# Transformer layer with convolution, stick-breaking attention and a gated feed-forward network

A Trainium2 kernel in Tile, and a series of changes to it. Each change is traced through the code, then its result is given.

The kernel runs one layer over 2048 rows in four groups of 512: input projection, a 31-tap convolution, stick-breaking attention, output projection, and a gated feed-forward part built from sums of weight and activation blocks. Generators such as `inproj`, `taps` and `attn` are interleaved by `PLAN`, and `need` makes one wait until another has recorded its piece in `done`. Operands are split into a high and a low part on ScalarE with VectorE or GpSimd, TensorE accumulates the products in PSUM, and DRAM tiles carry q, k, v and intermediate sums between phases. In attention each trip runs `scores` for one unit and `values` for the unit before it, so the two phases overlap. Tracked tile dependencies and slot releases order the engines, while `in_order` and `keep_in_program_order` add scheduling edges.

## The inputs

The reference program's inputs, by name, type and shape:

~~~text
x: float32 [1, 2048, 1024]
g_pre_mix: float32 [1, 1024]
w_in: float32 [1, 1024, 2560]
conv_w: float32 [1, 31, 1, 512]
conv_b: float32 [1, 512]
conv_ln_g: float32 [1, 512]
conv_ln_b: float32 [1, 512]
attn_norm_g: float32 [1, 8, 64]
w_out: float32 [1, 1024, 1024]
g_post_mix: float32 [1, 1024]
g_pre_ffn: float32 [1, 1024]
w_gate: float32 [1, 1024, 2816]
w_up: float32 [1, 1024, 2816]
w_down: float32 [1, 2816, 1024]
g_post_ffn: float32 [1, 1024]
~~~

## The kernel

This version passes the check below. Parts that the changes do not touch are left out, as marked.

~~~python
from contextlib import ExitStack
import heapq
from itertools import cycle
import concourse.bass as bass
import concourse.tile as tile
from concourse import mybir
from concourse.masks import make_identity
from concourse._compat import with_exitstack
F32 = mybir.dt.float32
F32R = mybir.dt.float32r
BF16 = mybir.dt.bfloat16
AF = mybir.ActivationFunctionType
ALU = mybir.AluOpType
AX = mybir.AxisListType
PSUM = bass.MemoryType.PSUM
DRAM = bass.MemoryType.DRAM
P = 128
S = 2048
D = 1024
KT = D // P
CH = 512
CB = CH // P
NH = 8
DH = 64
FF = 2816
NF = FF // P
G = 512
NG = S // G
TT = G // P
CW = 31
PAD = CW - 1
EPS = 1e-6
NEG = -1e30
NOM = 4
NA = 6
PLAN = (
    ("prep", 0, 6, ("scaled", 0, 0, 0)),
    ("in", 0, 110, ("stats", 1, 8, 1), ("turned", 1, 15, 1)),
# ... lines 39 to 64 left out
ATTN = ((46, 0.0), (850, 1.0))
TAPS = ((30, 0.0), (130, 0.168), (170, 0.25), (280, 0.418), (320, 0.5), (460, 0.668), (500, 0.75), (800, 0.918), (860, 1.0))
SUMS = ((330, 0.0), (900, 1.0))
def at(line, pos):
    for (x0, y0), (x1, y1) in zip(line, line[1:]):
        if pos < x1:
            return y0 + (y1 - y0) * max(pos - x0, 0) / (x1 - x0)
    return line[-1][1]
LAG = 4
TAPLAG = 8
FOLD = 3
BACK = 5
class Side:
    def __init__(self, gen, scale=1.0, makes=()):
        self.gen = gen
        self.makes = set(makes)
        self.scale = scale
        self.pos = 0.0
        self.wait = None
        self.over = False
    def step(self):
        if self.over or (self.wait is not None and not self.wait()):
            return False
# ... lines 88 to 98 left out
    def reach(self, pos):
        while self.pos < pos and self.step():
            pass
# ... lines 102 to 114 left out
RATE, ISSUE, AHEAD, LAND = 350.0, 450.0, 700.0, 5000.0
LINK = {("DVE", "PE"): 57, ("PE", "Activation"): 70, ("Activation", "DVE"): 33, ("Activation", "PE"): 54,
# ... lines 117 to 119 left out
HOP = 60.0
FLIGHT = 8
ROUNDS = 12
OVER = (("attn", "late"), ("mixed", "ffnt"), ("psum", "fpsum"))
def size_of(dt):
    return 2 if "bfloat16" in str(dt) else 4
def place(a):
    s = str(getattr(a.bass_ap.tensor, "space", DRAM)).split(".")[-1]
    return bass.MemoryType.PSUM if s == bass.MemoryType.PSUM else "SB" if s in ("SB", bass.MemoryType.SB) else bass.MemoryType.DRAM
def width(a):
    n = 1
    for _, c in a.ap[1:]:
        n *= int(c)
    return n
# ... lines 134 to 152 left out
def meet(a, b):
    return a[0] < b[1] and b[0] < a[1] and any(x < w and y < z for x, z in a[2] for y, w in b[2])
def holds(a, b):
    return (len(a[2]) == 1 and a[0] <= b[0] and b[1] <= a[1]
            and all(a[2][0][0] <= x and y <= a[2][0][1] for x, y in b[2]))
def cost(i, kind, eng, ins, outs):
    n = width(outs[0])
    if kind == "InstMatmult":
# ... lines 161 to 191 left out
class Op:
    def __init__(self, n, ins, eng, dma, busy, late, size):
        self.n, self.ins, self.eng, self.dma = n, ins, eng, dma
        self.busy, self.late, self.size = busy, late, size
        self.after, self.behind, self.tiles = set(), set(), set()
class Graph:
# ... lines 198 to 242 left out
    def pool(self, x):
        return self.root[x].tag.split("_")[-2]
    def roots(self, x):
        us = set(self.users[x])
        return [n for n in self.users[x] if not (self.ops[n].after | self.ops[n].behind) & us]
# ... lines 248 to 290 left out
        def wake(tag):
            if free[tag] and nxt[tag] < len(self.order[tag]):
                for m in parked.pop(self.order[tag][nxt[tag]], ()):
                    heapq.heappush(ready[ops[m].eng], (prio[m], m))
                    look.add(ops[m].eng)
# ... lines 296 to 371 left out
    def backward(self, start, stop, came):
        N = len(self.ops)
# ... lines 374 to 387 left out
        return [-end[N - 1 - n] for n in range(N)]
    def arrange(self):
        best = last = self.forward(self.ops, range(len(self.ops)))
        for _ in range(ROUNDS):
            last = self.forward(self.ops, self.backward(*last))
            if max(last[1]) < max(best[1]):
                best = last
        self.start = best[0]
ONLY = mybir.DependencyInfo(mybir.DependencyClass.NoSync, mybir.DependencyReason.SCHED_ONLY)
HELD = mybir.DependencyInfo(mybir.DependencyClass.Sync, mybir.DependencyReason.ANTI)
def in_order(tc, g, later):
    prev = {}
    for o in sorted(g.ops, key=lambda o: g.start[o.n]):
        if o.eng in prev:
            tc.add_manual_dep(o.ins, prev[o.eng].ins.name, ONLY)
        prev[o.eng] = o
    ends = {}
    for tag, names in g.order.items():
        d = ends[tag] = {}
        for m in (m for x in names for m in g.roots(x)):
            e = g.ops[m].eng
            if e not in d or g.start[d[e]] < g.start[m]:
                d[e] = m
    for i in later:
        for a in i.outs:
            t = a.bass_ap.tensor if hasattr(a, "bass_ap") else None
            if not hasattr(t, "tag_meta") or t.name in g.root or t.tag not in ends or place(a) == bass.MemoryType.DRAM:
                continue
            for e, m in ends[t.tag].items():
                tc.add_manual_dep(i, g.ops[m].ins.name, ONLY if e == str(i.engine).split(".")[-1] else HELD)
@with_exitstack
def layer_kernel(ctx: ExitStack, tc: tile.TileContext, x, xT, g_pre_mix, w_in, conv_w, conv_b, ln_g, ln_b,
                 attn_g, w_out, g_post_mix, g_pre_ffn, w_gate, w_up, w_down, g_post_ffn, out):
    nc = tc.nc
    cp = ctx.enter_context(tc.tile_pool(name="consts", bufs=1))
    dp = ctx.enter_context(tc.tile_pool(name="scratch", bufs=1, space=DRAM))
    cc = ctx.enter_context(tc.tile_pool(name="mixconsts", bufs=1))
    sp = ctx.enter_context(tc.tile_pool(name="small", bufs=2))
    wp = ctx.enter_context(tc.tile_pool(name="weights", bufs=2))
    rp = ctx.enter_context(tc.tile_pool(name="rows", bufs=3))
    mm = ctx.enter_context(tc.tile_pool(name="mm", bufs=2, space=PSUM))
    idr = cp.tile([P, P], F32R, name="idr")
    id32 = idr.bitcast(F32)
    nhalf = cp.tile([P, 8], F32, name="nhalf")
    nc.gpsimd.memset(nhalf, -0.5)
    rstd1 = cp.tile([P, S // P], F32, name="rstd1")
    rstd2 = cp.tile([P, S // P], F32, name="rstd2")
    hd = [dp.tile([P, D], F32, name=f"hd{t}") for t in range(S // P)]
    waiting = []
    def const(pool, name, src, shape):
        t = pool.tile(shape, F32, name=name)
        waiting.append((t, src))
        return t
    def load_consts(n):
        for t, src in waiting[:n]:
            nc.sync.dma_start(t, src)
        del waiting[:n]
    gpm = const(cp, "gpm", g_pre_mix, [P, KT])
    def bank(name):
        return mm.tile([P, G], F32, tag="mm", name=name)
    def ev(name, dt=F32, n=G):
        return rp.tile([P, n], dt, tag="ev", name=name, bufs=4)
    def row(name):
        return rp.tile([P, D], F32, tag="row", name=name, bufs=4)
    def gain(src):
        t = rp.tile([P, D], F32, tag="gain", name="gain", bufs=1)
        nc.sync.dma_start(t, src.partition_broadcast(P))
        return t
    def rstd_of(dst, ss, n, tag="ms", bufs=4):
        w = dst.shape[-1]
        m = sp.tile([P, 8], F32, tag=tag, name=tag, bufs=bufs)
        nc.gpsimd.tensor_scalar(m[:, 0:w], ss, 1.0 / n, EPS, ALU.mult, ALU.add)
        nc.gpsimd.tensor_tensor(dst, m[:, 0:w], nhalf[:, 0:w], ALU.pow)
    def rms_of(dst, src, junk=None):
        ss = sp.tile([P, 1], F32, tag="ss", name="ss", bufs=4)
        nc.scalar.activation(ev("junk", BF16, D) if junk is None else junk, src, AF.Square, accum_out=ss)
        rstd_of(dst, ss, D)
    kept = {}
    def load_w(w):
        src, n = w
        H = wp.tile([P, D], F32R, tag="wH", name="wH", bufs=3)
        L = wp.tile([P, D], F32R, tag="wL", name="wL", bufs=3)
        key = id(src), n
        raw = wp.tile([P, D], F32, tag="raw", name="raw")
# ... lines 472 to 477 left out
        kept[key] = dp.tile([P, D], F32, name=f"wL_{len(kept)}")
        nc.sync.dma_start(kept[key], L.bitcast(F32))
        return H, L
    def half_w(w):
        src, n = w
        r = wp.tile([P, D], F32, tag="raw", name="raw")
        H = wp.tile([P, D], F32R, tag="wH", name="wH", bufs=3)
        L = wp.tile([P, D], F32R, tag="wL", name="wL", bufs=3)
# ... lines 486 to 490 left out
        def __init__(self, srcs, ahead=2, load=load_w):
            self.srcs = list(srcs)
            self.load = load
            self.tiles = []
            self.n = 0
            self.ahead = ahead
        def next(self):
            while len(self.tiles) < min(self.n + 1 + self.ahead, len(self.srcs)):
                self.tiles.append(self.load(self.srcs[len(self.tiles)]))
            self.n += 1
            return self.tiles[self.n - 1]
    def split(ps, H, L):
        nc.scalar.activation(H, ps, AF.Copy)
        nc.vector.tensor_tensor(L, ps, H.bitcast(F32), ALU.subtract)
# ... lines 505 to 513 left out
    def to_col(rows, k, Hs, Ls, g, banks=bank):
        ps = banks("tps")
        for t in range(TT):
            nc.tensor.transpose(ps[:, t * P:(t + 1) * P], rows[t][:, k * P:(k + 1) * P], id32)
        H = Hs[k // 4][:, k % 4, :]
        nc.scalar.activation(H, ps, AF.Copy, scale=g[:, k:k + 1])
        nc.vector.scalar_tensor_tensor(Ls[k // 4][:, k % 4, :], ps, g[:, k:k + 1], H.bitcast(F32), ALU.mult,
                                       ALU.subtract)
    A = ExitStack()
    M = ExitStack()
    edge = ctx.enter_context(tc.tile_pool(name="edge", bufs=1, side="right"))
    nc.gpsimd.memset(edge.tile([P, 56], F32, name="edge"), 0.0)
    cm = M.enter_context(tc.tile_pool(name="mixed", bufs=1, side="right"))
    xp = ctx.enter_context(tc.tile_pool(name="acts", bufs=1))
    C = ExitStack()
    fup = C.enter_context(tc.tile_pool(name="sums", bufs=1))
    vp = C.enter_context(tc.tile_pool(name="conv", bufs=1))
    ap = A.enter_context(tc.tile_pool(name="attn", bufs=2))
    pp = A.enter_context(tc.tile_pool(name="psum", bufs=2, space=PSUM))
    cw = const(cc, "cw", conv_w, [P, CB, CW])
    small4 = cc.tile([P, 4, CB], F32, name="small4")
    cb_, ag, lng, lnb = (small4[:, i, :] for i in range(4))
    waiting += [(cb_, conv_b), (ag, attn_g)]
    waiting += [(v, w.rearrange("(c p) -> p c", p=P)) for v, w in ((lng, ln_g), (lnb, ln_b))]
    gpf = const(cc, "gpf", g_pre_ffn, [P, KT])
    ident = ev("ident")[:, 0:P]
    make_identity(nc, ident)
    nc.vector.tensor_copy(idr, ident)
    msk = cc.tile([P, P], F32, name="msk")
    nc.gpsimd.memset(msk, NEG)
    nc.gpsimd.affine_select(msk, msk, pattern=[[1, P]], compare_op=ALU.is_ge, fill=0.0, base=0,
                            channel_multiplier=-1)
    one = cc.tile([P, 1], F32, name="one")
    nc.gpsimd.memset(one, 1.0)
    gl = []
    for c in range(CB):
        t = vp.tile([P, PAD + G], F32, name=f"glu{c}")
        nc.gpsimd.memset(t[:, 0:PAD], 0.0)
        gl.append(t)
    qd = {}
    kd = {}
    vd = {}
    for g in range(NG):
        for h in range(NH):
            qd[h, g] = dp.tile([2, DH, G], F32R, name=f"qd{h}_{g}")
            kd[h, g] = dp.tile([P, G], F32R, name=f"kd{h}_{g}")
        for p in range(CB):
            vd[p, g] = dp.tile([P, 2, G], F32R, name=f"vd{p}_{g}")
    done = set()
    class need:
        def __init__(self, *what):
            self.what = what
        def __call__(self):
            return all(w in done for w in self.what)
        def lacks(self):
            return {w[0] for w in self.what if w not in done}
    xs = {}
    rows = {}
    def scaled(T):
        r = row("xrow")
        nc.sync.dma_start(r, x[T * P:(T + 1) * P, :])
        rs = sp.tile([P, 1], F32, tag="rs", name="rs", bufs=4)
        rms_of(rs, r)
        nc.vector.tensor_scalar(r, r, rs, None, ALU.mult)
        rows[T] = r
    rbs = {}
    def stats(T):
        r = row("xrow")
        nc.sync.dma_start(r, x[T * P:(T + 1) * P, :])
        rms_of(rstd1[:, T:T + 1], r, r)
        done.add(("stats", T))
    def turned(T):
        g, kp = divmod(T, TT)
        if kp == 0:
# ... lines 588 to 592 left out
            rb = fup.tile([P, G], F32, tag="rb", name="rb")
# ... lines 594 to 600 left out
    def hscaled(T):
        assert ("h", T) in done
        r = row("hrow")
        nc.sync.dma_start(r, hd[T])
        nc.vector.tensor_scalar(r, r, rstd2[:, T:T + 1], None, ALU.mult)
        rows["h", T] = r
    def cols(rs, tiles, g, banks=bank):
        for k in range(KT):
            to_col(rs, k, *tiles, g, banks)
            yield 1
    def prep(g):
        xs[g] = xtiles()
        if g == 0:
            idle = cycle(("z", "at"))
            yield from cols([rows[t] for t in range(TT)], xs[g], gpm,
                            lambda name: pp.tile([P, G], F32, tag=next(idle), name=name))
            return
        Hs, Ls = xs[g]
        for k in range(KT):
            r = rows["x", g * TT + k // 2][:, k % 2, :]
            H = Hs[k // 4][:, k % 4, :]
# ... lines 622 to 625 left out
    def xtiles():
        Hs, Ls = [], []
        for hf in range(2):
            H = xp.tile([P, 4, G], F32R, tag="xH", name="xH", bufs=2)
            L = xp.tile([P, 4, G], F32R, tag="xL", name="xL", bufs=2)
            Hs.append(H)
            Ls.append(L)
        return Hs, Ls
    base = {"val": 0, "gate": CB, "q": 2 * CB, "k": 3 * CB, "v": 4 * CB}
    def inproj(g, order):
        Hs, Ls = xs[g]
        aH = [lambda k: Hs[k // 4][:, k % 4, :]]
        aL = [lambda k: Ls[k // 4][:, k % 4, :]]
        wts = Weights([(w_in, base[kind] + c) for kind, c in order])
        sg = None
        later = None
        for kind, c in order:
            ps = bank("inps")
            dense([ps], *wts.next(), aH, aL)
            if later is not None:
                later()
                later = None
            if kind == "gate":
                sg = ev("sg")
                nc.scalar.activation(sg, ps, AF.Sigmoid)
            elif kind == "val":
                if g > 0:
                    yield need(("taps", g - 1, c))
                    nc.gpsimd.tensor_copy(gl[c][:, 0:PAD], gl[c][:, G:G + PAD])
                nc.vector.tensor_tensor(gl[c][:, PAD:PAD + G], ps, sg, ALU.mult)
            elif kind == "v":
                vs = ev("vs")
                nc.scalar.activation(vs, ps, AF.Copy)
                def later(c=c, vs=vs):
                    pt = bank("vps").rearrange("p (t h d) -> p t h d", t=TT, h=2)
                    for t in range(TT):
                        nc.tensor.transpose(pt[:, t, :, :].rearrange("p h d -> p (h d)"), vs[:, t * P:(t + 1) * P],
                                            id32)
                    for h in range(2):
                        vt = ev("vt", F32R)
                        v4 = vt.rearrange("p (t l d) -> p t l d", t=TT, l=2)
                        split(pt[:, :, h, :], v4[:, :, 0, :], v4[:, :, 1, :])
                        nc.sync.dma_start(vd[c, g][:, h, :].bitcast(F32), vt.bitcast(F32))
                    done.add(("v", g, c))
            else:
                H = ev("qkH", F32R)
                L = ev("qkL", F32R)
                split(ps, H, L)
                for h in range(2):
                    hp = slice(h * DH, (h + 1) * DH)
                    if kind == "q":
                        dsts = (qd[2 * c + h, g][0], qd[2 * c + h, g][1])
                    else:
                        dsts = (kd[2 * c + h, g][0:DH, :], kd[2 * c + h, g][DH:P, :])
                    nc.sync.dma_start(dsts[0].bitcast(F32), H[hp, :].bitcast(F32))
                    nc.sync.dma_start(dsts[1].bitcast(F32), L[hp, :].bitcast(F32))
            if kind != "v":
                done.add((kind, g, c))
# ... lines 684 to 687 left out
    def taps(g):
        acc = conv[g] = vp.tile([P, CB, G], F32, tag="acc", name="acc", bufs=2)
        for c in range(CB):
            yield need(("val", g, c))
            a = pp.tile([P, G], F32, tag="cv", name="cv", bufs=1)
# ... lines 693 to 702 left out
    def convnorm(g, acc):
        for t in range(TT):
            ts_ = slice(t * P, (t + 1) * P)
            ps = pp.tile([P, G], F32, tag="cv", name="lps", bufs=1).rearrange("p (c t) -> p c t", c=CB)
# ... lines 707 to 710 left out
            st = sp.tile([P, 6], F32, tag="st", name="st")
            nc.vector.bn_stats(st, ps.rearrange("p c t -> p (c t)"))
            mv = sp.tile([P, 3], F32, tag="mv", name="mv")
# ... lines 714 to 718 left out
        for c in range(CB):
            ps = pp.tile([P, G], F32, tag="cv", name="cps", bufs=1)
# ... lines 721 to 730 left out
    def xtile():
        return [xp.tile([P, 4, G], F32R, tag=tag, name=tag, bufs=2) for tag in ("xH", "xL")]
    def mixed(g, part, tiles=xtile):
        yield need(("attn" if part else "conv", g))
        H, L = mc[g, part] = tiles()
        ms = [ma[g, p] if part else conv[g][:, p, :] for p in range(CB)]
        for k in range(CB):
            nc.scalar.activation(H[:, k, :], ms[k], AF.Copy)
            nc.vector.tensor_tensor(L[:, k, :], ms[k], H[:, k, :].bitcast(F32), ALU.subtract)
        if part:
            done.add(("mix", g))
        yield 1
    ma = {}
    def attn(g):
        heads = {}
        def begin(h):
            QH = ap.tile([P, G], F32R, tag="QH", name="QH")
            QL = ap.tile([P, G], F32R, tag="QL", name="QL")
            for i in range(2):
                hp = slice(i * DH, (i + 1) * DH)
                nc.sync.dma_start(QH[hp, :].bitcast(F32), qd[h, g][0].bitcast(F32))
                nc.sync.dma_start(QL[hp, :].bitcast(F32), qd[h, g][1].bitcast(F32))
            return dict(QH=QH, QL=QL, prev=[one] * TT, o=None)
        def fetch(h, c):
            K = ap.tile([P, G], F32R, tag="K", name="K")
            V = ap.tile([P, G], F32R, tag="V", name="V")
            nc.sync.dma_start(K.bitcast(F32), kd[h, c].bitcast(F32))
            nc.sync.dma_start(V.bitcast(F32), vd[h // 2, c][:, h % 2, :].bitcast(F32))
            return dict(h=h, c=c, K=K, V=V, A=[])
        def scores(u, j):
            hd_ = heads[u["h"]]
            diag = u["c"] == g
            w = (j + 1) * P if diag else G
            K = u["K"]
            z = pp.tile([P, G], F32, tag="z", name="z")
            late = g == NG - 1 and u["h"] >= NH // 2
            js = slice(j * P, (j + 1) * P)
            nc.tensor.matmul(z[:, 0:w], hd_["QL"][:, js], K[:, 0:w], start=True, stop=False)
            nc.tensor.matmul(z[:, 0:w], hd_["QH"][:, js], K[:, 0:w], start=False, stop=True)
            if diag:
                nc.vector.tensor_tensor(z[:, w - P:w], z[:, w - P:w], msk, ALU.add)
            om = ap.tile([P, G + 9], F32, tag="om", name="om", bufs=NOM)
            nc.gpsimd.tensor_copy(om[:, G:G + 1], hd_["prev"][j])
            nc.scalar.activation(om[:, G - w:G], z[:, 0:w], AF.Sigmoid, scale=-0.125)
            a = ap.tile([P, G], F32, tag="A", name="A", bufs=NA)
            nc.scalar.activation(a[:, 0:w], z[:, 0:w], AF.Sigmoid, scale=0.125)
            r = om[:, G - w:G + 1][:, ::-1]
            nc.vector.tensor_tensor_scan(r, r, (one if late else z[:, 0:1]).to_broadcast([P, w + 1]), one, ALU.mult, ALU.bypass)
            nc.gpsimd.tensor_tensor(a[:, 0:w], a[:, 0:w], om[:, G - w + 1:G + 1], ALU.mult)
            pv = sp.tile([P, 1], F32, tag="pv", name="pv", bufs=8)
            nc.gpsimd.tensor_copy(pv, om[:, G - w:G - w + 1])
            hd_["prev"][j] = pv
            u["A"].append(a)
            return w
        def values(u, b):
            hd_ = heads[u["h"]]
            diag = u["c"] == g
            if hd_["o"] is None:
                hd_["o"] = pp.tile([P, G], F32, tag="o", name="o", bufs=1)
            o = hd_["o"]
            q0 = b * P if diag else 0
            pt = pp.tile([P, G], F32, tag="at", name="at")
            for j in range(q0 // P, TT):
                nc.tensor.transpose(pt[:, j * P:(j + 1) * P], u["A"][j][:, b * P:(b + 1) * P], id32)
            TH = ap.tile([P, G], F32R, tag="TH", name="TH")
            TL = ap.tile([P, G], F32R, tag="TL", name="TL")
            split(pt[:, q0:G], TH[:, q0:G], TL[:, q0:G])
            vb = u["V"][:, b * P:(b + 1) * P]
            nc.tensor.matmul(o[:, q0:G], vb, TH[:, q0:G], start=diag and b == 0, stop=False)
            nc.tensor.matmul(o[:, q0:G], vb, TL[:, q0:G], start=False, stop=u["c"] == 0 and b == TT - 1)
            return G - q0
        pair = {}
        def fold_halves(h):
            p = h // 2
            if h % 2 == 0:
                ot = ap.tile([P, TT, 2, DH], F32, tag="ot", name="ot", bufs=1)
# ... lines 807 to 809 left out
            pf = pp.tile([P, TT, 2, DH], F32, tag="at", name="pf")
# ... lines 811 to 813 left out
            if h % 2 == 1:
                o3 = ot.rearrange("p t h d -> p (t h) d")
                sq = ap.tile([P, 2 * TT, DH], F32, tag="oT", name="sq", bufs=1)
                nc.scalar.activation(sq, o3, AF.Square)
                ss = sp.tile([P, 2, 8], F32, tag="ss8", name="ss8")
# ... lines 819 to 821 left out
        def back(h):
            p = h // 2
            ot = pair[p]
            pt = pp.tile([P, G], F32, tag="at", name="po")
            for j in range(TT):
                nc.tensor.transpose(pt[:, j * P:(j + 1) * P], ot[:, j, :, :].rearrange("p h d -> p (h d)"), id32)
            m = cm.tile([P, G], F32, tag=f"ma{p}", name="ma", bufs=2)
# ... lines 829 to 833 left out
        for n in range(len(units) + 1):
            u = None
            if n < len(units):
                h, c = units[n]
                if c == g:
# ... lines 839 to 841 left out
            for i in range(TT):
                w = 0
                if u is not None:
                    w += scores(u, i)
                if last is not None:
                    w += values(last, i)
                later = [(k - 1, fn, a) for k, fn, a in later]
                while later and later[0][0] <= 0:
                    _, fn, a = later.pop(0)
                    if fn is back and g > 1:
                        yield need(("mix", g - 2))
                    fn(a)
                yield w
            if last is not None and last["c"] == 0:
                h = last["h"]
                oT = ap.tile([P, G], F32, tag="oT", name="oT", bufs=1)
                nc.scalar.activation(oT, heads[h]["o"], AF.Copy)
                heads[h]["oT"] = oT
                later.append((FOLD, fold_halves, h))
                if h % 2:
                    later.append((BACK, back, h))
            last = u
        for _, fn, a in later:
            if fn is back and g > 1:
                yield need(("mix", g - 2))
# ... lines 867 to 869 left out
    def outproj(g, part):
        H, L = mc[g, part]
        if not part:
            ys[g] = big()
        wts = Weights([(w_out, CB * e + 2 * part + i) for e in range(2) for i in range(2)])
        for e in range(2):
            es = slice(e * G, (e + 1) * G)
            ws = [wts.next() for _ in range(2)]
            for t in range(TT):
                us = slice(t * P, (t + 1) * P)
                ps = bank("ops")
                for k in range(CB):
                    WH, WL = (m[:, k % 2 * G:(k % 2 + 1) * G] for m in ws[k // 2])
# ... lines 883 to 894 left out
    def big():
        t = [cm.tile([P, 2, D], F32, tag="big", name="big", bufs=2) for _ in range(2)]
        return [t[i // 2][:, i % 2, :] for i in range(TT)]
    gpo = []
    def residual(T):
        for _ in residual_parts(T, row("xr"), row("junk")):
            pass
    def residual_parts(T, r, junk=None, keep=False):
# ... lines 903 to 907 left out
        rs = sp.tile([P, 1], F32, tag="rs", name="rs", bufs=4)
# ... lines 909 to 923 left out
    HF = NF // 2
    add, sub, mult = ALU.add, ALU.subtract, ALU.mult
    W = (w_gate, w_up)
    def two(t):
        return t[:, 0:G], t[:, G:2 * G]
    def four(t):
        return [t[:, i, :] for i in range(4)]
    def f32(t):
        return t.bitcast(F32)
    def matmul(ps, a, b, **flags):
        return nc.tensor.matmul(ps, a, b, skip_group_check=True, **flags)
    stored = {}
    def store(t, *key, eng=nc.sync):
        stored[key] = dp.tile([P, *t.shape[1:]], F32, name="_".join(str(k) for k in key))
        eng.dma_start(stored[key], t)
    def part(t, k, n, *key, eng=nc.sync):
        if key not in stored:
            stored[key] = dp.tile([P, n, G], F32, name="_".join(str(k) for k in key))
        eng.dma_start(stored[key][:, k, :], t)
    fx = {}
    def ffn_in(g):
        Hs, Ls = fx[g] = xtiles()
        for k in range(KT):
            to_col([rows["h", g * TT + t] for t in range(TT)], k, Hs, Ls, gpf)
            for i, ts in enumerate((Hs, Ls)):
                store(f32(ts[k // 4][:, k % 4, :]), "fx", g, k, i)
            yield 1
    def c11(g):
        Hs, Ls = fx[g]
        t = cm.tile([P, 2, D], F32, tag="big", name="c11", bufs=2)
# ... lines 954 to 968 left out
    def sums_split(HL, k, t, eng=nc.gpsimd):
        H, L = (m[:, k, :] for m in HL)
        nc.scalar.activation(H, t, AF.Copy)
        eng.tensor_tensor(L, t, f32(H), sub)
    def sum_in(g, n, H, L, eng=nc.vector):
        for k in range(4):
            t = ev("sumin")
            nc.sync.dma_start(t, stored["B", g, n][:, k, :])
            sums_split((H, L), k, t, eng)
    def p4(g):
        Hs, Ls = ([xp.tile([P, 4, G], F32R, tag=tag, name=tag, bufs=2)] for tag in ("xH", "xL"))
        sum_in(g, 4, Hs[0], Ls[0])
        wts = Weights([(w, j + HF) for j in range(HF) for w in W], load=half_w)
        for j in range(HF):
            for i in range(2):
                WH, WL = wts.next()
# ... lines 985 to 993 left out
    def sums():
        def piece(w, j, e):
            t = fup.tile([P, G], F32, tag="sum", name="sum", bufs=3)
            nc.sync.dma_start(t, w[j][:, e * G:(e + 1) * G])
            return t
        late = []
        def combine(c, a, b, op, *key):
            nc.gpsimd.tensor_tensor(c, a, b, op)
            late.append((c, *key))
# ... lines 1003 to 1026 left out
        def turn(k, name):
            ps = banks(name)
            for t in range(TT):
                nc.tensor.transpose(ps[:, t * P:(t + 1) * P], rows["h", (g + 1) * TT + t][:, k * P:(k + 1) * P], id32)
            return ps
        def piece(k, i):
            t = ev("piece")
            nc.sync.dma_start(t, stored["fx", g, k, i])
            return t
        def halves(n, t):
            if n == 4 and t4:
                sums_split(t4, k, t)
            else:
                part(t, k, TT, "B", g, n)
# ... lines 1041 to 1062 left out
    def tprep(T):
        g, k = divmod(T, TT)
        if k == 0:
            t = cm.tile([P, 2, D], F32, tag="big", name="tmp", bufs=2)
            tmp_[:] = [t[:, i // 2, i % 2 * G:(i % 2 + 1) * G] for i in range(4)]
        for _ in input_sums(g, k, tmp_):
            pass
# ... lines 1070 to 1072 left out
    def chain(gens):
        for gen in gens:
            yield from gen
# ... lines 1076 to 1083 left out
    def each(fn):
        def gen(g):
            for t in range(TT):
                fn(g * TT + t)
                yield 1
        return gen
# ... lines 1090 to 1094 left out
    for name, g, cost, *mid in PLAN:
# ... lines 1096 to 1101 left out
        def due(n):
            while todo and n >= todo[0][0]:
                _, _, f_, q = todo.pop(0)
                f_(q)
# ... lines 1106 to 1116 left out
        due(1e9)
    while any([sd.step() for sd, _ in sides]):
        pass
    assert all(sd.over for sd, _ in sides)
    A.close()
    with ExitStack() as E:
        ep = E.enter_context(tc.tile_pool(name="late", bufs=1, reuse_waits="tile"))
        fb = E.enter_context(tc.tile_pool(name="fpsum", bufs=6, space=PSUM, reuse_waits="tile"))
        def gu(name):
            return fb.tile([P, G], F32, tag="gu", name=name)
        def operand(*slots, dt=F32R):
            return [pool.tile([P, 4, G], dt, tag=tag, name=f"{tag}_", bufs=2 if pool is xp else 1)
                    for pool, tag in slots]
# ... lines 1130 to 1134 left out
            pass
        for _ in outproj(NG - 1, 1):
            pass
        mixer = Graph(nc.cur_bb.bb.instructions)
        traced = len(nc.cur_bb.bb.instructions)
        mixer.arrange()
        acc3, more = (vp.tile([P, CB, G], F32, tag="acc", name="accf", bufs=2) for _ in range(2))
        acc, more = four(acc3), four(more)
        sums3, us = acc3[:, 0:3, :], acc[0:3]
        free = [t[:, 0:G] for t in gl] + more[0:2] + [acc[3]]
        free += [fup.tile([P, G], F32, tag="rb", name="rbf")]
        free += [fup.tile([P, G], F32, tag="sum", name="sumf", bufs=3) for _ in range(3)]
# ... lines 1147 to 1149 left out
        def product(ps, n, A, B, start):
            (AH, AL), (BH, BL) = A[n], B[n]
            for k in range(4):
                kc = slice(k * P, (k + 1) * P)
                for a, b, first, last in ((AL, BH, k == 0, False), (AH, BH, False, False), (AH, BL, False, k == 3)):
                    tc.keep_in_program_order(
                        matmul(ps, a[:, kc], b[:, k, :], start=start and first, stop=last))
        def operands(g, slots, eng=nc.vector):
            for n, sl in slots:
                B[g][n] = operand(*sl)
                sum_in(g, n, *B[g][n], eng)
        def weights(g, i, j, A):
# ... lines 1162 to 1169 left out
            for ns in ((6, 7), (5, 3)):
                r = wp.tile([P, D], F32, tag="raw", name="raw") if ns[0] == 6 else row("raw2")
# ... lines 1172 to 1174 left out
            if "p4" not in A:
                H, L = A[4] = two(rp.tile([P, D], F32R, tag="row", name="a22h", bufs=4))
                nc.scalar.activation(H, ra[:, 0:G], AF.Copy)
                A["L"] = lambda H=H, L=L: dve(L, ra[:, 0:G], f32(H), sub)
            for r, ns in raws:
                H = wp.tile([P, D], F32R, tag="wH", name="wH", bufs=3)
                L = wp.tile([P, D], F32R, tag="wL", name="wL", bufs=3)
                for n, h, l, t in zip(ns, two(H), two(L), two(r)):
                    nc.scalar.activation(h, t, AF.Copy)
                    nc.gpsimd.tensor_tensor(l, t, f32(h), sub)
                    A[n] = h, l
                yield
        u = {}
        def dve(*args):
            return tc.keep_in_program_order(nc.vector.tensor_tensor(*args)).ins
        def result(i, at, c):
            if i:
                return lambda: dve(u[at], c, u[at], mult)
            u[at] = next(gs)
            nc.scalar.activation(u[at], c, AF.Silu)
            return lambda: None
        def hidden(g, j):
# ... lines 1197 to 1200 left out
            for n, t in ((1, a11), (4, a22)):
                late.append([1, t, "u", g, n, j])
            yield
            dve(a21, a21, a11, sub)
            dve(s4, a12, s2, sub)
            for n, t in ((7, a21), (2, a12)):
                late.append([1, t, "u", g, n, j])
            late.append([1, sums3, "u3", g, j])
            yield
        late = []
        def flush(n):
            for e in late:
                e[0] -= 1
            while n and late and late[0][0] < 0:
                store(*late.pop(0)[1:])
                n -= 1
        blocks = [(g, i, j) for g in (0, NG - 2) for j in range(HF) for i in range(2)]
        B = {0: {}, NG - 2: {}}
        def five(early, todo):
            NB = len(blocks)
            class Block:
# ... lines 1222 to 1231 left out
                def mul(self, ps, n, start):
                    product(ps, n, self.A, B[self.g], start)
                    flush(2)
                def first(self):
                    self.b2 = gu("b2")
                    self.mul(self.b2, 6, True)
                def second(self):
                    self.u2 = next(u_)
                    self.sum = dve(self.u2, self.b2, self.s1, add)
                def split(self):
                    if "L" in self.A:
                        self.A["L"]()
# ... lines 1244 to 1246 left out
            b.split()
            b.first()
            b.second()
            with tc.issue_after(b.sum):
                operands(0, [(3, e[0:2])])
            behind = []
            more_h = []
            for n in range(NB):
# ... lines 1255 to 1257 left out
                nxt = Block(n + 1) if n + 1 < NB else None
                for fn, *args in behind:
                    fn(*args)
                c11 = result(b.i, (1, 1), b.c11)
                b.mul(b3, 5, True)
# ... lines 1263 to 1270 left out
                if nxt:
                    next(nxt.ahead)
                    nxt.first()
                for fn, *args in early.get(n, ()):
                    fn(*args)
                c11()
                c22 = result(b.i, (2, 2), u3)
# ... lines 1278 to 1297 left out
                b = nxt
            for fn, *args in behind:
                fn(*args)
            next(more_h.pop())
            assert next(more, None) is None
            next(more_wd)
            for _ in range(12):
                flush(2)
        operands(0, [(6, x2), (5, x2), (7, e[4:6])])
        R = []
        last = NG - 2
        def down_sums():
            wd = cycle([p for _ in range(2) for t in operand(*x2, dt=F32) for p in four(t)])
            def piece(j, e, c):
                t = next(wd)
                nc.sync.dma_start(t, w_down[j][:, c * G:(c + 1) * G])
                return t
            def pinned(*args):
                tc.keep_in_program_order(nc.gpsimd.tensor_tensor(*args))
            def get(j):
                return piece(j, 0, 1), piece(j, 0, 0), piece(j + HF, 0, 1), piece(j + HF, 0, 0)
            nxt = get(0)
            yield
            for j in range(HF):
                b12, b11, b22, b21 = nxt
                pinned(b11, b12, b11, sub)
                late.append([1, b11, "wd", j, 5])
                yield
                pinned(b12, b12, b22, sub)
                late.append([1, b12, "wd", j, 7])
                yield
                pinned(b22, b22, b11, sub)
                late.append([1, b22, "wd", j, 6])
                yield
                pinned(b21, b21, b22, sub)
                late.append([1, b21, "wd", j, 4])
                yield
                if j + 1 < HF:
                    nxt = get(j + 1)
        def steps():
# ... lines 1338 to 1343 left out
            t = rp.tile([P, D], F32, tag="gain", name="tmp", bufs=1)
# ... lines 1345 to 1349 left out
            R.append(ctx.enter_context(tc.tile_pool(name="ffnt", bufs=1, side="right", reuse_waits="tile")))
# ... lines 1351 to 1370 left out
        def fetch(g, n, j):
            w, t = next(wr), next(ur)
            plain = {1: (j, 0), 2: (j + HF, 0), 3: (j + HF, 1)}
            if n in plain:
                f, c = plain[n]
                nc.sync.dma_start(w, w_down[f][:, c * G:(c + 1) * G])
            else:
                nc.sync.dma_start(w, stored["wd", j, n])
            nc.sync.dma_start(t, stored["u3", g, j][:, (5, 6, 3).index(n), :] if n in (5, 6, 3) else stored["u", g, n, j])
            WH, WL, UH, UL = (next(r) for r in (wHr, wLr, uHr, uLr))
            nc.scalar.activation(WH, w, AF.Copy)
            nc.gpsimd.tensor_tensor(WL, w, f32(WH), sub)
            nc.scalar.activation(UH, t, AF.Copy)
            nc.vector.tensor_tensor(UL, t, f32(UH), sub)
            return WH, WL, UH, UL
        ss = {}
        def squares(T, c, t, eng=nc.gpsimd):
            g, q = T // (2 * TT), T % (2 * TT)
            if g not in ss:
                ss[g] = sp.tile([P, 2, 8], F32, tag="ss8", name="ss")
            nc.scalar.activation(junk, t, AF.Square, scale=D ** -0.5, accum_out=ss[g][:, c, q:q + 1])
            eng.tensor_tensor(t, t, gm[:, c * G:(c + 1) * G], mult)
        def scale_of(T, c):
            if c:
                return scales.pop(T)
            ms = sp.tile([P, 1], F32, tag="msa", name="msf", bufs=4)
            g, q = T // (2 * TT), T % (2 * TT)
            nc.gpsimd.tensor_scalar(ms, ss[g][:, 0, q:q + 1], ss[g][:, 1, q:q + 1], EPS, add, add)
            rs = sp.tile([P, 1], F32, tag="rs", name="rs", bufs=4)
            nc.gpsimd.tensor_tensor(rs, ms, nhalf[:, 0:1], ALU.pow)
            scales[T] = rs
            return rs
        scales = {}
        def finish(T, r, t, c):
            rs = scale_of(T, c)
            cs_ = slice(c * G, (c + 1) * G)
            tc.keep_in_program_order(
                nc.vector.scalar_tensor_tensor(r[:, cs_], t, rs, r[:, cs_], mult, add))
        def put(T, r):
            nc.sync.dma_start(out[T * P:(T + 1) * P, :], r)
        def rest(T, r, cs):
            return [(finish, T, r, t, c) for c, t in enumerate(cs)] + [(put, T, r)]
        LASTJ = 3
# ... lines 1414 to 1419 left out
        def slot(i, t, ps):
            g, n, j = slots[i]
            WH, WL, UH, UL = got[i]
            tc_ = slice(t * P, (t + 1) * P)
            for a, b, first, last in ((UL, WH, n in (1, 6, 5) and j == 0, False), (UH, WH, False, False),
                                      (UH, WL, False, j == HF - 1)):
                tc.keep_in_program_order(matmul(ps, a[:, tc_], b, start=first, stop=last))
        for i, (g, n, j) in enumerate(slots):
            TA, TB = g * TT, (g + 1) * TT
            while len(got) < min(i + 4, len(slots)):
                got.append(fetch(*slots[len(got)]))
            if j == 0 and n in (1, 6, 5):
                pss = next(new)()
            ending = i >= len(slots) - LASTJ
            if not ending:
                for t, ps in enumerate(pss):
# ... lines 1436 to 1439 left out
            if j == HF - 1:
                for t, ps in enumerate(pss):
# ... lines 1442 to 1455 left out
                    else:
# ... lines 1457 to 1460 left out
                        if ending:
                            squares(TA + t, 1, u2s[t], nc.vector)
                            for fn, *args in rest(TA + t, hrows[TT + t], (c11s[t], u2s[t])):
                                fn(*args)
                        else:
                            jobs.append((squares, TA + t, 1, u2s[t]))
                            jobs += rest(TA + t, hrows[TT + t], (c11s[t], u2s[t]))
            elif jobs:
                left = len(slots) - i - LASTJ
                for _ in range(-(-len(jobs) // max(left, 1)) if left < HF else 2 if jobs[0][0] is put else 1):
                    if jobs:
                        fn, *args = jobs.pop(0)
                        fn(*args)
        assert not jobs
    in_order(tc, mixer, list(nc.cur_bb.bb.instructions)[traced:])
    C.close()
def _layout(inputs):
    import numpy as np
    a = {k: np.asarray(v) for k, v in inputs.items()}
    def cols(w):
        w = w.reshape(KT, P, -1, P)
        return np.ascontiguousarray(w.transpose(2, 1, 0, 3)).reshape(-1, P, D)
    def halves(w):
        w = w.reshape(CB, 2, P, 2, G)
        return np.ascontiguousarray(w.transpose(3, 0, 2, 1, 4)).reshape(-1, P, D)
    def part(v):
        return np.ascontiguousarray(v.reshape(-1, P).T)
    return [
        ("x", a["x"].reshape(S, D)),
        ("xT", np.ascontiguousarray(a["x"].reshape(NG, G, CB, 2, P).transpose(0, 2, 4, 3, 1))),
        ("g_pre_mix", part(a["g_pre_mix"])),
        ("w_in", cols(a["w_in"])),
        ("conv_w", np.ascontiguousarray(a["conv_w"].reshape(CW, CB, P).transpose(2, 1, 0))),
        ("conv_b", part(a["conv_b"])),
        ("conv_ln_g", a["conv_ln_g"].reshape(CH)),
        ("conv_ln_b", a["conv_ln_b"].reshape(CH)),
        ("attn_norm_g", part(a["attn_norm_g"])),
        ("w_out", halves(a["w_out"])),
        ("g_post_mix", a["g_post_mix"].reshape(D)),
        ("g_pre_ffn", part(a["g_pre_ffn"])),
        ("w_gate", cols(a["w_gate"])),
        ("w_up", cols(a["w_up"])),
        ("w_down", a["w_down"].reshape(NF, P, D)),
        ("g_post_ffn", a["g_post_ffn"].reshape(D)),
    ]
def kernel(**inputs):
# ... lines 1507 to 1513 left out
    for name, a in _layout(inputs):
        a = _np.ascontiguousarray(a)
        arrays[f"in_{name}_dram"] = a
        args.append(nc.dram_tensor(f"in_{name}_dram", a.shape, _mybir.dt.from_np(a.dtype), kind="ExternalInput").ap())
    args.append(nc.dram_tensor("out_0_dram", (S, D), _mybir.dt.float32, kind="ExternalOutput").ap())
# ... lines 1519 to 1523 left out
~~~

## The check

Each version is built for the chip and then run in the instruction-level simulator with its race detector on. The run must end, and the outputs must be finite and agree with the reference within bounds. A version can fail by a data race (a PSUM bank conflict among them), a semaphore race, a deadlock, NaN or inf, wrong values, a read of memory that it has not written, or a refusal by the build. The simulator fills memory that was never written with NaN and refuses most reads of bytes that still belong to an earlier tile. Tile gives a tile its slot at its first write; tiles of one tag take their slots in the order in which the code first writes them, while other ready work may be reordered; a deadlock over slots is found when the kernel is built.

## Change 1, to the kernel above

~~~diff
--- before.py
+++ after.py
@@ -30,9 +30,7 @@
 CW = 31
 PAD = CW - 1
 EPS = 1e-6
-NEG = -1e30
-NOM = 4
-NA = 6
+NOM = 8
 PLAN = (
     ("prep", 0, 6, ("scaled", 0, 0, 0)),
     ("in", 0, 110, ("stats", 1, 8, 1), ("turned", 1, 15, 1)),
@@ -539,10 +537,12 @@
     ident = ev("ident")[:, 0:P]
     make_identity(nc, ident)
     nc.vector.tensor_copy(idr, ident)
-    msk = cc.tile([P, P], F32, name="msk")
-    nc.gpsimd.memset(msk, NEG)
-    nc.gpsimd.affine_select(msk, msk, pattern=[[1, P]], compare_op=ALU.is_ge, fill=0.0, base=0,
+    lower = ap.tile([P, G], F32, name="lower", bufs=1)
+    nc.gpsimd.memset(lower, 0.0)
+    nc.gpsimd.affine_select(lower, lower, pattern=[[1, G]], compare_op=ALU.not_equal, fill=1.0, base=P + 1 - G,
                             channel_multiplier=-1)
+    vlast = cc.tile([P, 48], F32, name="vlast")
+    nc.gpsimd.memset(vlast, 0.0)
     one = cc.tile([P, 1], F32, name="one")
     nc.gpsimd.memset(one, 1.0)
     gl = []
@@ -553,6 +553,7 @@
     qd = {}
     kd = {}
     vd = {}
+    vsd = [dp.tile([P, S + 1], F32, name=f"vs{c}") for c in range(CB)]
     for g in range(NG):
         for h in range(NH):
             qd[h, g] = dp.tile([2, DH, G], F32R, name=f"qd{h}_{g}")
@@ -656,7 +657,12 @@
             elif kind == "v":
                 vs = ev("vs")
                 nc.scalar.activation(vs, ps, AF.Copy)
-                def later(c=c, vs=vs):
+                nc.sync.dma_start(vsd[c][:, g * G + 1:(g + 1) * G + 1], vs)
+                step = ev("step")
+                nc.gpsimd.tensor_tensor(step[:, 1:G], vs[:, 0:G - 1], vs[:, 1:G], ALU.subtract)
+                nc.gpsimd.tensor_tensor(step[:, 0:1], vlast[:, c:c + 1], vs[:, 0:1], ALU.subtract)
+                nc.gpsimd.tensor_copy(vlast[:, c:c + 1], vs[:, G - 1:G])
+                def later(c=c, vs=step):
                     pt = bank("vps").rearrange("p (t h d) -> p t h d", t=TT, h=2)
                     for t in range(TT):
                         nc.tensor.transpose(pt[:, t, :, :].rearrange("p h d -> p (h d)"), vs[:, t * P:(t + 1) * P],
@@ -750,7 +756,7 @@
                 hp = slice(i * DH, (i + 1) * DH)
                 nc.sync.dma_start(QH[hp, :].bitcast(F32), qd[h, g][0].bitcast(F32))
                 nc.sync.dma_start(QL[hp, :].bitcast(F32), qd[h, g][1].bitcast(F32))
-            return dict(QH=QH, QL=QL, prev=[one] * TT, o=None)
+            return dict(QH=QH, QL=QL, prev=[lower[:, 0:1]] * TT, o=None)
         def fetch(h, c):
             K = ap.tile([P, G], F32R, tag="K", name="K")
             V = ap.tile([P, G], F32R, tag="V", name="V")
@@ -767,20 +773,19 @@
             js = slice(j * P, (j + 1) * P)
             nc.tensor.matmul(z[:, 0:w], hd_["QL"][:, js], K[:, 0:w], start=True, stop=False)
             nc.tensor.matmul(z[:, 0:w], hd_["QH"][:, js], K[:, 0:w], start=False, stop=True)
+            om = ap.tile([P, G], F32, tag="om", name="om", bufs=NOM)
+            nc.scalar.activation(om[:, 0:w], z[:, 0:w], AF.Sigmoid, scale=-0.125)
+            r = om[:, 0:w][:, ::-1]
             if diag:
-                nc.vector.tensor_tensor(z[:, w - P:w], z[:, w - P:w], msk, ALU.add)
-            om = ap.tile([P, G + 9], F32, tag="om", name="om", bufs=NOM)
-            nc.gpsimd.tensor_copy(om[:, G:G + 1], hd_["prev"][j])
-            nc.scalar.activation(om[:, G - w:G], z[:, 0:w], AF.Sigmoid, scale=-0.125)
-            a = ap.tile([P, G], F32, tag="A", name="A", bufs=NA)
-            nc.scalar.activation(a[:, 0:w], z[:, 0:w], AF.Sigmoid, scale=0.125)
-            r = om[:, G - w:G + 1][:, ::-1]
-            nc.vector.tensor_tensor_scan(r, r, (one if late else z[:, 0:1]).to_broadcast([P, w + 1]), one, ALU.mult, ALU.bypass)
-            nc.gpsimd.tensor_tensor(a[:, 0:w], a[:, 0:w], om[:, G - w + 1:G + 1], ALU.mult)
-            pv = sp.tile([P, 1], F32, tag="pv", name="pv", bufs=8)
-            nc.gpsimd.tensor_copy(pv, om[:, G - w:G - w + 1])
-            hd_["prev"][j] = pv
-            u["A"].append(a)
+                nc.vector.tensor_tensor_scan(r, lower[:, G - w:G][:, ::-1], r, hd_["prev"][j], ALU.add, ALU.mult)
+            else:
+                nc.vector.tensor_tensor_scan(r, r, (one if late else z[:, 0:1]).to_broadcast([P, w]), hd_["prev"][j],
+                                             ALU.mult, ALU.bypass)
+            hd_["prev"][j] = om[:, 0:1]
+            if w == P and g:
+                hd_["prev"][j] = sp.tile([P, 1], F32, tag="pv", name="pv", bufs=2)
+                nc.gpsimd.tensor_tensor(hd_["prev"][j], om[:, 0:1], lower[:, G - P - 1:G - P], ALU.add)
+            u["A"].append(om)
             return w
         def values(u, b):
             hd_ = heads[u["h"]]
~~~

Attention now multiplies running products in `om` by differences `step` of neighbouring v rows, with `lower` replacing `msk` in the diagonal scan. Two things are to be checked: whether `o`, as copied into `oT`, equals the full weighted sum of v under this rewriting, and whether `NOM = 8` slots keep each `om` until its transposes and the next scan's `prev` read are done.

`scores` leaves in `om` at key j the product R_j of sigmoid(-z/8) over keys j to q-1, and zero from the query's own position q onward, because `lower` brings in its single 1 at key q-1. The kernel above weights v_j by `a`, which is R_{j+1} - R_j with R_q = 1. `step` holds v_{j-1} - v_j, so `values` accumulates the sum of R_j(v_{j-1} - v_j) over j < q. Summation by parts gives the wanted row as that sum plus v_{q-1}. At q = 1 the wanted row is (1 - R_0)v_0, while `o` holds -R_0 v_0.

`nc.scalar.activation(oT, heads[h]["o"], AF.Copy)` copies `o`, and the next line hands the copy on. `vsd` is a name of this diff, whose only access to it is the DMA out of `vs`.

The slots hold: one trip has four `om` of `u` and four of `last`, which makes eight, and `prev` is read while its `om` is still `last`. The values are what fails: every query after the first lacks one whole v row per head.

Verdict: it gives wrong values.

Result: the version gave wrong values.

~~~text
output 0 (1, 2048, 1024): relative error 1.074e+00 (under 2e-2 is asked for); farthest at (0, 179, 77): -5.414156913757324 for 4.489881992340088
~~~

## Change 2, to the kernel above

~~~diff
--- before.py
+++ after.py
@@ -30,9 +30,7 @@
 CW = 31
 PAD = CW - 1
 EPS = 1e-6
-NEG = -1e30
-NOM = 4
-NA = 6
+NOM = 8
 PLAN = (
     ("prep", 0, 6, ("scaled", 0, 0, 0)),
     ("in", 0, 110, ("stats", 1, 8, 1), ("turned", 1, 15, 1)),
@@ -539,10 +537,12 @@
     ident = ev("ident")[:, 0:P]
     make_identity(nc, ident)
     nc.vector.tensor_copy(idr, ident)
-    msk = cc.tile([P, P], F32, name="msk")
-    nc.gpsimd.memset(msk, NEG)
-    nc.gpsimd.affine_select(msk, msk, pattern=[[1, P]], compare_op=ALU.is_ge, fill=0.0, base=0,
+    lower = ap.tile([P, G], F32, name="lower", bufs=1)
+    nc.gpsimd.memset(lower, 0.0)
+    nc.gpsimd.affine_select(lower, lower, pattern=[[1, G]], compare_op=ALU.not_equal, fill=1.0, base=P + 1 - G,
                             channel_multiplier=-1)
+    vlast = cc.tile([P, 48], F32, name="vlast")
+    nc.gpsimd.memset(vlast, 0.0)
     one = cc.tile([P, 1], F32, name="one")
     nc.gpsimd.memset(one, 1.0)
     gl = []
@@ -553,6 +553,7 @@
     qd = {}
     kd = {}
     vd = {}
+    vsd = [dp.tile([P, S + 1], F32, name=f"vs{c}") for c in range(CB)]
     for g in range(NG):
         for h in range(NH):
             qd[h, g] = dp.tile([2, DH, G], F32R, name=f"qd{h}_{g}")
@@ -656,7 +657,12 @@
             elif kind == "v":
                 vs = ev("vs")
                 nc.scalar.activation(vs, ps, AF.Copy)
-                def later(c=c, vs=vs):
+                nc.sync.dma_start(vsd[c][:, g * G + 1:(g + 1) * G + 1], vs)
+                step = ev("step")
+                nc.gpsimd.tensor_tensor(step[:, 1:G], vs[:, 0:G - 1], vs[:, 1:G], ALU.subtract)
+                nc.gpsimd.tensor_tensor(step[:, 0:1], vlast[:, c:c + 1], vs[:, 0:1], ALU.subtract)
+                nc.gpsimd.tensor_copy(vlast[:, c:c + 1], vs[:, G - 1:G])
+                def later(c=c, vs=step):
                     pt = bank("vps").rearrange("p (t h d) -> p t h d", t=TT, h=2)
                     for t in range(TT):
                         nc.tensor.transpose(pt[:, t, :, :].rearrange("p h d -> p (h d)"), vs[:, t * P:(t + 1) * P],
@@ -750,7 +756,7 @@
                 hp = slice(i * DH, (i + 1) * DH)
                 nc.sync.dma_start(QH[hp, :].bitcast(F32), qd[h, g][0].bitcast(F32))
                 nc.sync.dma_start(QL[hp, :].bitcast(F32), qd[h, g][1].bitcast(F32))
-            return dict(QH=QH, QL=QL, prev=[one] * TT, o=None)
+            return dict(QH=QH, QL=QL, prev=[lower[:, 0:1]] * TT, o=None)
         def fetch(h, c):
             K = ap.tile([P, G], F32R, tag="K", name="K")
             V = ap.tile([P, G], F32R, tag="V", name="V")
@@ -767,20 +773,19 @@
             js = slice(j * P, (j + 1) * P)
             nc.tensor.matmul(z[:, 0:w], hd_["QL"][:, js], K[:, 0:w], start=True, stop=False)
             nc.tensor.matmul(z[:, 0:w], hd_["QH"][:, js], K[:, 0:w], start=False, stop=True)
+            om = ap.tile([P, G], F32, tag="om", name="om", bufs=NOM)
+            nc.scalar.activation(om[:, 0:w], z[:, 0:w], AF.Sigmoid, scale=-0.125)
+            r = om[:, 0:w][:, ::-1]
             if diag:
-                nc.vector.tensor_tensor(z[:, w - P:w], z[:, w - P:w], msk, ALU.add)
-            om = ap.tile([P, G + 9], F32, tag="om", name="om", bufs=NOM)
-            nc.gpsimd.tensor_copy(om[:, G:G + 1], hd_["prev"][j])
-            nc.scalar.activation(om[:, G - w:G], z[:, 0:w], AF.Sigmoid, scale=-0.125)
-            a = ap.tile([P, G], F32, tag="A", name="A", bufs=NA)
-            nc.scalar.activation(a[:, 0:w], z[:, 0:w], AF.Sigmoid, scale=0.125)
-            r = om[:, G - w:G + 1][:, ::-1]
-            nc.vector.tensor_tensor_scan(r, r, (one if late else z[:, 0:1]).to_broadcast([P, w + 1]), one, ALU.mult, ALU.bypass)
-            nc.gpsimd.tensor_tensor(a[:, 0:w], a[:, 0:w], om[:, G - w + 1:G + 1], ALU.mult)
-            pv = sp.tile([P, 1], F32, tag="pv", name="pv", bufs=8)
-            nc.gpsimd.tensor_copy(pv, om[:, G - w:G - w + 1])
-            hd_["prev"][j] = pv
-            u["A"].append(a)
+                nc.vector.tensor_tensor_scan(r, lower[:, G - w:G][:, ::-1], r, hd_["prev"][j], ALU.add, ALU.mult)
+            else:
+                nc.vector.tensor_tensor_scan(r, r, (one if late else z[:, 0:1]).to_broadcast([P, w]), hd_["prev"][j],
+                                             ALU.mult, ALU.bypass)
+            hd_["prev"][j] = om[:, 0:1]
+            if w == P and g:
+                hd_["prev"][j] = sp.tile([P, 1], F32, tag="pv", name="pv", bufs=2)
+                nc.gpsimd.tensor_tensor(hd_["prev"][j], om[:, 0:1], lower[:, G - P - 1:G - P], ALU.add)
+            u["A"].append(om)
             return w
         def values(u, b):
             hd_ = heads[u["h"]]
@@ -856,6 +861,14 @@
                 h = last["h"]
                 oT = ap.tile([P, G], F32, tag="oT", name="oT", bufs=1)
                 nc.scalar.activation(oT, heads[h]["o"], AF.Copy)
+                if h % 2 == 0:
+                    vsh = ap.tile([P, G], F32, tag="vsh", name="vsh", bufs=1)
+                    n = int(g == 0)
+                    if n:
+                        nc.gpsimd.memset(vsh[:, 0:n], 0.0)
+                    nc.sync.dma_start(vsh[:, n:G], vsd[h // 2][:, g * G + n:(g + 1) * G])
+                hp = slice(h % 2 * DH, (h % 2 + 1) * DH)
+                nc.gpsimd.tensor_tensor(oT[hp, :], oT[hp, :], vsh[hp, :], ALU.add)
                 heads[h]["oT"] = oT
                 later.append((FOLD, fold_halves, h))
                 if h % 2:
~~~

Attention now multiplies running products in `om` by differences `step` of neighbouring v rows, and adds `vsh`, read from `vsd`, to half of `oT`. Two things are to be checked: whether `vsh` gives each query its preceding v row exactly once after `fold_halves`, and whether `NOM = 8` slots keep each `om` until its transposes and the next scan's `prev` read are done.

`om` ends with R_j, the product of sigmoid(-z/8) over keys j to q-1, and zero from q on. `V` holds `step`, v_{j-1} - v_j, so the wanted sum of (R_{j+1} - R_j)v_j equals `o` plus v_{q-1}. `vsd` column s+1 holds v_s, and `vsh` column i takes column g*G+i, which is v_{q-1} for q = g*G+i. Column 0 of `vsd`, never written, is skipped by `n`, and the memset zeroes column 0 of `vsh` in its place. The DMA into `vsd` stands in the code before the DMAs into `vd` of the same piece, which `fetch` reads before `vsh` is loaded. In `vt`, `l=2` separates high and low parts, so `o` has them in partitions 0-63 and 64-127, and the output is their sum. `hp` takes the rows that head h has in `vs`, and `vsh[hp, :]` enters one half only, hence once.

A trip writes four `om` for `u` while `values(last, i)` transposes the four of `last`: eight tiles. The ninth is first written after `values(last, 3)` of the trip before. `o` has one slot, opened on the diagonal and stopped at `c` = 0; a head's chunks follow each other in `units`, so the `prev` column is read while its tile is `last`. For p = 0 of tile 0, `pv` adds the 1 that the slice misses.

Verdict: it passes the check.

Result: the version passed the check.

## Change 3, on top of change 2

~~~diff
--- before.py
+++ after.py
@@ -657,12 +657,7 @@
             elif kind == "v":
                 vs = ev("vs")
                 nc.scalar.activation(vs, ps, AF.Copy)
-                nc.sync.dma_start(vsd[c][:, g * G + 1:(g + 1) * G + 1], vs)
-                step = ev("step")
-                nc.gpsimd.tensor_tensor(step[:, 1:G], vs[:, 0:G - 1], vs[:, 1:G], ALU.subtract)
-                nc.gpsimd.tensor_tensor(step[:, 0:1], vlast[:, c:c + 1], vs[:, 0:1], ALU.subtract)
-                nc.gpsimd.tensor_copy(vlast[:, c:c + 1], vs[:, G - 1:G])
-                def later(c=c, vs=step):
+                def later(c=c, vs=vs):
                     pt = bank("vps").rearrange("p (t h d) -> p t h d", t=TT, h=2)
                     for t in range(TT):
                         nc.tensor.transpose(pt[:, t, :, :].rearrange("p h d -> p (h d)"), vs[:, t * P:(t + 1) * P],
~~~

The v branch of `inproj` again transposes `vs` itself into `vd`, without the `step` differences, the `vlast` updates and the DMA into `vsd`. Two things are to be checked: whether the rows that `values` reads from `V` are those that the running products in `om` must multiply, and whether every byte of `vsd` that is loaded into `vsh` has been written.

`values` multiplies `om` by `vb`, a slice of `u["V"]`, which `fetch` loads from `vd`. `om` holds R_j, the product of sigmoid(-z/8) over keys j to q-1, and the weight of v_j is R_{j+1} - R_j. R_j must therefore meet v_{j-1} - v_j, yet `later` now binds `vs` itself, so `vd` holds v_j. That makes a wrong sum, but a finite one, which only the comparison at the end of the run can show.

`vsd` is still allocated as four DRAM tiles of [128, 2049]. In the version it starts from, its writer was the DMA from `vs` in the v branch, one per `c` and group, and the diff deletes that line. The reader stays in `attn`: `nc.sync.dma_start(vsh[:, n:G], vsd[h // 2][:, g * G + n:(g + 1) * G])`. For head 0 at `g == 0`, `n` is 1, the memset covers column 0 of `vsh`, and the DMA reads 128 partitions by 511 columns of `vsd[0]`. Not one of these elements has been written. They are NaN at the load, before any output can be compared.

Verdict: it produces NaN or inf.

Result: the version produced NaN or inf.

~~~text
NonfiniteError: vs0_146 has 65408 nan elements, 100%
~~~

## Change 4, on top of change 2

~~~diff
--- before.py
+++ after.py
@@ -756,7 +756,7 @@
                 hp = slice(i * DH, (i + 1) * DH)
                 nc.sync.dma_start(QH[hp, :].bitcast(F32), qd[h, g][0].bitcast(F32))
                 nc.sync.dma_start(QL[hp, :].bitcast(F32), qd[h, g][1].bitcast(F32))
-            return dict(QH=QH, QL=QL, prev=[lower[:, 0:1]] * TT, o=None)
+            return dict(QH=QH, QL=QL, prev=[one] * TT, o=None)
         def fetch(h, c):
             K = ap.tile([P, G], F32R, tag="K", name="K")
             V = ap.tile([P, G], F32R, tag="V", name="V")
~~~

Each head's scan carry `prev` now starts from `one` instead of the column `lower[:, 0:1]`. Two things are to be checked: whether the diagonal add-then-multiply scan leaves zero in `om` at keys from the query's own position onward, and whether the carry handed on through `om[:, 0:1]` or `pv` equals each query's product over the keys already passed.

The diagonal scan computes state = (lower + state) * r from key w-1 down, starting at `prev`. `lower` is 1 only at column p + G - P - 1, which in the slice `lower[:, G - w:G]` is key w - P - 1 + p, one below the query's position q = w - P + p. Keys q to w-1 are to be excluded. The largest q is w-1, so key w-1 is excluded in every row. With the state starting at 1, that key gets (0 + 1) * sigmoid(-z/8), which is above zero, and the keys down to q get running products in place of zero. `values` multiplies all of them by `step` rows of keys the query must not see.

At key q-1 the state is (1 + s) * r, where s is the product over the excluded keys. `om[:, 0:1]` thus carries 1 + s times the true product into the next chunk. For p = 127, s is one factor, so with z = 0 the carry is 1.5 times too large. For p = 0 of tile 0 the slice holds no 1, and `pv` becomes s + 1 where 1 is due. Both places break, so the outputs are wrong.

Verdict: it gives wrong values.

Result: the version gave wrong values.

~~~text
output 0 (1, 2048, 1024): relative error 5.147e-01 (under 2e-2 is asked for); farthest at (0, 1046, 502): 1.5952823162078857 for -3.388827323913574
~~~
